# A change to a kernel

A Trainium2 kernel in raw Bass. Each change is traced through the code before it is run; then its result is given, and at the end why.

## The inputs

From the reference program:

~~~python
D_MODEL = 1024
BATCH = 1
SEQ = 256
DEPTH = 1
GRID_W = 64
CTX_LEN = 256
MLA_HEADS = 8
MLA_NOPE = 64
MLA_ROPE = 32
MLA_QK = MLA_NOPE + MLA_ROPE
MLA_V = 64
Q_LORA = 384
KV_LORA = 256
NA_HEADS = 8
NA_DIM = 64
NA_WIN_H = 8
NA_WIN_W = 16
MIX_WIDTH = MLA_HEADS * MLA_V + NA_HEADS * NA_DIM
Q_COLS = Q_LORA + NA_HEADS * NA_DIM
KV_COLS = KV_LORA + MLA_ROPE + 2 * NA_HEADS * NA_DIM
N_GROUPS = 4
EXPERTS_PER_GROUP = 4
N_EXPERTS = N_GROUPS * EXPERTS_PER_GROUP
TOP_K_IN_GROUP = 2
D_EXPERT = 512
Q_BLOCK = 128
ROPE_THETA = 10000.0
NORM_EPS = 1e-6
MASK_VALUE = -1e30
CHUNK = 64
MEM_LEN = 256
CONV_DIM = D_MODEL
CONV_WIDTH = 3
SB_HEADS = 16
SB_HEAD_DIM = 64
SB_DIM = SB_HEADS * SB_HEAD_DIM
SB_BLOCK = 128
X_HEADS = 4
X_HEAD_DIM = 256
X_DIM = X_HEADS * X_HEAD_DIM
N_BRANCH = 3
D_FF = 4 * D_MODEL
EPS = 1e-6
IN_SPLITS = [CONV_DIM, CONV_DIM, CONV_DIM, SB_DIM, SB_DIM, SB_DIM, X_DIM, N_BRANCH * D_MODEL]
IN_COLS = int(sum(IN_SPLITS))
_drawn_inputs = setup_inputs
def setup_inputs(seed=0):
    out = dict(first_inputs(seed))
    for name, value in second_inputs(seed + 1).items():
        if name != "x":
            out[name + "_2"] = value
    return out
def setup_inputs(seed=0):
    import zlib
    import numpy as np
    out = dict(_drawn_inputs(seed))
    spreads = {}
    factors = {'norm_attn_g': 8.0,
     'norm_ffn_g': 4.568,
     'q_a_norm_g': 8.0,
     'kv_a_norm_g': 8.0,
     'na_rel_bias': 4.199,
     'b_router_group': 7.813,
     'b_router_expert': 8.0,
     'g_mix_2': 2.999,
     'g_mem_2': 8.0,
     'q_norm_g_2': 8.0,
     'k_norm_g_2': 8.0,
     'g_mlp_2': 13.015}
    for name, (base, spread) in spreads.items():
        noise = np.random.default_rng([zlib.crc32(name.encode()), seed]).standard_normal(out[name].shape)
        drawn = base * np.exp(spread * noise) if base else spread * noise
        out[name] = __import__('jax').numpy.asarray(drawn.astype(out[name].dtype))
    for name, factor in factors.items():
        out[name] = (out[name] * factor).astype(out[name].dtype)
    return out
~~~

## The kernel

This version passes the check below. Parts that the changes do not touch are left out, as marked.

~~~python
import numpy as np
import concourse.bass as bass
from concourse import mybir
from contextlib import ExitStack
P = 128
D = 1024
KC = D // P
T = 256
TT = T // P
HEADS, NOPE, ROPE, VDIM = 8, 64, 32, 64
Q_LORA, KV_LORA = 384, 256
QC, KVC = Q_LORA // P, KV_LORA // P
NA_HEADS, NA_DIM = 8, 64
GRID_W, NA_WIN_H, NA_WIN_W = 64, 8, 16
EXPERTS, GROUPS, PER_GROUP, D_EXPERT = 16, 4, 4, 512
SB_HEADS, SB_DIM = 16, 64
X_HEADS, X_DIM = 4, 256
D_FF = 4096
SLABS = D_FF // D_EXPERT
EPS = 1e-6
MASKED = -1e30
UNIT = 2048
UNIT_COUNTS = [
# ... lines 24 to 36 left out
FIRST_UNIT, UNITS = {}, 0
# ... lines 38 to 40 left out
RAW, SPLIT = 4, 2
COL = {}
N_COLS = 0
# ... lines 44 to 48 left out
CONST = {}
N_CONST = 0
# ... lines 51 to 54 left out
ATT = 2 * (HEADS + NA_HEADS)
ATT_MLA = 2 * HEADS
LEAD = 3
XQ_AT = {g: (g - 1) // 2 for g in range(1, 2 * KC, 2)}
def plan_blocks():
# ... lines 60 to 69 left out
    r += [("q", j) for j in range(8)] + [("kn", j) for j in range(4)] + [("v", t) for t in range(4)]
    q += [("S", a) for a in range(ATT)]
    for a in range(ATT + 2):
        if a < ATT:
            r += [("PT", a)]
            if a % 2 == 0:
# ... lines 76 to 91 left out
    for g in range(SB_HEADS + 2):
# ... lines 93 to 96 left out
        if 1 <= g <= SB_HEADS:
            r += [("rc", g - 1)]
        if g >= 2 and g % 2 == 0:
            r += [("sbo", (g - 2) // 2)]
    for j in range(8):
# ... lines 102 to 116 left out
R_AT, Q_AT = plan_blocks()
# ... lines 118 to 131 left out
UNIT_END = unit_ends()
DOWNS_BEFORE = [sum(k is None for k in UNIT_END[:n + 1]) for n in range(UNITS)]
NORMS = {"ctx_x": (KC, 512, D), "qa": (QC, T, Q_LORA), "kva": (KVC, 512, KV_LORA), "mem": (KC, T, D),
# ... lines 135 to 142 left out
NORM_NAMES = list(NORMS)
def build_program(nc, weights, xcm_d, cols_d, const_d, bias_d, out_d):
    f32, f32r = mybir.dt.float32, mybir.dt.float32r
    ALU, ACT, AX = mybir.AluOpType, mybir.ActivationFunctionType, mybir.AxisListType
    with ExitStack() as ctx:
        def sb(name, shape, dt=f32):
            return ctx.enter_context(nc.sbuf_tensor(name, shape, dt))
        def sem(name):
            return ctx.enter_context(nc.semaphore(name))
        def chunks(ap, k):
            return ap.rearrange("p (k n) -> p k n", k=k)
# ... lines 154 to 173 left out
        def const(name):
            return consts[:, CONST[name]]
        def col(name, k=None):
            s = COL[name]
            return cols[:, s] if k is None else cols[:, s.start + k:s.start + k + 1]
# ... lines 179 to 209 left out
        R = [ctx.enter_context(nc.psum_tensor(f"r{i}", [P, 512], f32)) for i in range(4)]
        Q = [ctx.enter_context(nc.psum_tensor(f"q{i}", [P, 512], f32)) for i in range(4)]
# ... lines 212 to 247 left out
        def probs(a):
            return mla_probs[:, a % 2, :] if a < ATT_MLA else na_probs[:, a % 4, :]
        def r_bank(*key):
            return R[R_AT[key] % 4]
        def wait_full(e, *key):
            e.wait_ge(r_full[R_AT[key] % 4], R_AT[key] // 4 + 1)
            return R[R_AT[key] % 4]
        def wait_out(e, *key):
            e.wait_ge(r_out[R_AT[key] % 4], R_AT[key] // 4 + 1)
        def out_sem(*key):
            return r_out[R_AT[key] % 4]
        def wait_qfull(e, *key):
            e.wait_ge(q_full[Q_AT[key] % 4], Q_AT[key] // 4 + 1)
            return Q[Q_AT[key] % 4]
        def wait_qout(e, *key):
            e.wait_ge(q_out[Q_AT[key] % 4], Q_AT[key] // 4 + 1)
        def qout_sem(*key):
            return q_out[Q_AT[key] % 4]
        def norm_io(name):
            if name == "ctx_x":
                return full_k, h_hi, h_lo
            if name == "qa":
                return qa_f, qa_hi, qa_lo
            if name == "kva":
                return kva_f, kva_hi, kva_lo
            if name == "mem":
                return chunks(full[:, 2048:4096], KC), mem_hi, mem_lo
            return chunks(full[:, 0:2048], KC), half_hi, half_lo
        U = FIRST_UNIT
        MOE_B, MLP_B = R_AT[("moe", 0)], R_AT[("mlp", 0)]
# ... lines 278 to 300 left out
        def _(pool):
            step = [0]
            def link(ins):
                step[0] += 1
                ins.then_inc(pool_step, 1)
                pool.wait_ge(pool_step, step[0])
# ... lines 307 to 320 left out
            def gates(i, e):
                weight = comb_all[:, i * 2 + e, :]
                for f in range(4):
                    b = MOE_B + 8 * e + f
                    pool.wait_ge(cols_in, 32)
                    pool.wait_ge(r_out[b % 4], i * 4 + (b // 4 + 1))
                    nc.gpsimd.tensor_tensor(gate_f[:, f, :], gate_f[:, f, :], weight, ALU.mult)\
                        .then_inc(gated, 1)
# ... lines 329 to 331 left out
            def merge(branch, gate, gates, first=False):
                for j in range(KC):
                    wait_out(pool, branch, j)
                    wait_out(pool, gate, j)
                    if gate == "gate2" and j >= 4:
                        pool.wait_ge(gate2_done, j - 3)
                    if first:
# ... lines 339 to 348 left out
        def _(act):
            next_unit = [0]
            def split(n):
                act.wait_ge(raw_in[n % RAW], 16 * (n // RAW + 1))
                if n >= SPLIT and UNIT_END[n - SPLIT] is not None and UNIT_END[n - SPLIT][0] == "mod":
                    act.wait_ge(mod_filled, UNIT_END[n - SPLIT][1] + 1)
                elif n >= SPLIT and UNIT_END[n - SPLIT] in Q_AT:
                    wait_qfull(act, *UNIT_END[n - SPLIT])
                elif n >= SPLIT and UNIT_END[n - SPLIT] is not None:
                    wait_full(act, *UNIT_END[n - SPLIT])
                elif n >= SPLIT:
                    act.wait_ge(down_used, DOWNS_BEFORE[n - SPLIT])
                nc.scalar.activation(w_hi[:, n % SPLIT, :], raw[:, n % RAW, :], ACT.Copy).then_inc(hi_done, 1)
            def ahead(n):
                while next_unit[0] <= min(n + 1, UNITS - 1):
                    split(next_unit[0])
                    next_unit[0] += 1
            def mod_rows_out(u):
                if u >= 2:
                    wait_full(act, "mod", u - 2)
                act.wait_ge(mod_filled, u + 1)
                nc.scalar.activation(mod_rows[:, u % 2, :], r_bank("mod", u)[:, 0:T], ACT.Copy).then_inc(mod_copied, 1)
            def copy_out(dst, *key, w=T, func=ACT.Copy):
                b = wait_full(act, *key)
                nc.scalar.activation(dst, b[:, 0:w], func).then_inc(out_sem(*key), 1)
            def copy_out_q(dst, *key):
                b = wait_qfull(act, *key)
                nc.scalar.activation(dst, b[:, 0:T], ACT.Copy).then_inc(qout_sem(*key), 1)
            def root(name):
                _, w, feats = NORMS[name]
                b = wait_full(act, "ss", name)
                nc.scalar.activation(rt[:, NORM_NAMES.index(name) % 2, 0:w], b[:, 0:w], ACT.Sqrt, bias=const("eps"),
                                     scale=1.0 / feats).then_inc(out_sem("ss", name), 1)
# ... lines 382 to 389 left out
                            ins = nc.scalar.activation(hi[:, k, T * s:T * s + T], f[:, k, T * s:T * s + T],
                                                       ACT.Identity, bias=mod[:, shift, k, s:s + 1])
                    else:
                        ins = nc.scalar.activation(hi[:, k, :], f[:, k, :], ACT.Identity, bias=mod[:, shift, k, 0:1])
                    ins.then_inc(part_hi, 1)
            def square(name, k, src):
                nc.scalar.activation(norm_io(name)[0][:, k, :], src, ACT.Square).then_inc(squared, 1)
            act.wait_ge(cols_in, 32)
            nc.scalar.activation(cond_s[:, :], col("c"), ACT.Silu).then_inc(cond_step, 1)
            act.wait_ge(cond_step, 1)
            nc.scalar.activation(cond_hi.rearrange("p k (s n) -> p (k s) n", s=2),
                                 cond_s[:, :].unsqueeze(2).to_broadcast([P, 16, 64]), ACT.Copy).then_inc(cond_step, 1)
            nc.scalar.activation(wr_hi[:, :], col("w_r"), ACT.Copy).then_inc(cond_step, 1)
            for u in range(4):
                ahead(U["mod"] + u + 1)
                mod_rows_out(u)
            act.wait_ge(tokens_in, 32)
            for k in range(KC):
                nc.scalar.activation(full_k[:, k, 0:T], x[:, k, :], ACT.Square)
                nc.scalar.activation(full_k[:, k, T:512], c2[:, k, :], ACT.Square).then_inc(squared, 1)
            root("ctx_x")
            for u in range(4, 8):
                ahead(U["mod"] + min(u + 1, 7))
                mod_rows_out(u)
            upper("ctx_x", 0)
            act.wait_ge(part_lo, PART0["ctx_x"] + KC)
            for j in range(5):
                ahead(U["lat"] + j // 2)
                dst, w = (qlat[:, j, :], T) if j < 3 else (kvlat[:, j - 3, :], 512)
                copy_out(dst, "lat", j, w=w)
            ahead(U["lat"] + 3)
            for j in range(5):
                wait_out(act, "lat", j)
                if j < 3:
                    square("qa", j, qlat[:, j, :])
                else:
                    square("kva", j - 3, kvlat[:, j - 3, :])
            for j in range(4):
                ahead(U["naq"] + j // 2)
                copy_out(naq[:, j, :], "naq", j)
            for j in range(4):
                ahead(U["nak"] + j // 2)
                copy_out(nak[:, j, :], "nak", j, w=512)
            for u in range(2):
                for t in range(4):
                    ahead(U["nav"] + u)
                    copy_out(nav[:, t, T * u:T * u + T], "nav", u, t)
            root("qa")
            root("kva")
            upper("qa")
            upper("kva")
            for j in range(4):
                ahead(U["uq"])
                copy_out(qn[:, j, :], "q", j)
            ahead(U["ukv"])
            for j in range(4):
                copy_out(kn[:, j, :], "kn", j, w=512)
            for t in range(4):
                copy_out(vm[:, t, :], "v", t, w=512)
            ahead(U["mod2"] - 1)
            def exp_tile(a):
                act.wait_ge(negmax_ready, a + 1)
                if a < ATT_MLA:
                    if a >= 2:
                        wait_full(act, "PT", a - 2)
                    s = Q[Q_AT[("S", a)] % 4]
                    nc.scalar.activation(probs(a), s[:, :], ACT.Exp, bias=stat[:, 2 + a % 2:3 + a % 2],
                                         scale=(NOPE + ROPE) ** -0.5, accum_out=stat[:, 4 + a % 2:5 + a % 2])\
                        .then_inc(qout_sem("S", a), 1)
                else:
                    nc.scalar.activation(probs(a), probs(a), ACT.Exp,
                                         bias=stat[:, 2 + a % 2:3 + a % 2], accum_out=stat[:, 4 + a % 2:5 + a % 2])\
                        .then_inc(na_exp, 1)
            def turn_tile(a):
                h, t = a // 2, a % 2
                b = wait_full(act, "PT", a)
                if h >= 2 and h % 2 == 0:
                    act.wait_ge(first_head, h // 2)
                elif h >= 2:
                    wait_full(act, "O", (h - 2) // 2)
                nc.scalar.activation(probs_t[h % 2][:, :, P * t:P * t + P], chunks(b[:, :], 4), ACT.Copy)\
                    .then_inc(out_sem("PT", a), 1)
            def o_upper(c):
                b = wait_full(act, "O", c)
                nc.scalar.activation(half_hi[:, c, :], b[:, 0:T], ACT.Copy).then_inc(o_hi, 1)
            for a in range(ATT + 3):
                if a < ATT:
                    exp_tile(a)
                if a % 2 == 0 and 2 <= a <= ATT:
                    mod_rows_out(8 + (a - 2) // 2)
                if 1 <= a <= ATT:
                    turn_tile(a - 1)
                if a % 2 == 1 and a < ATT:
                    ahead(U["mod2"] + a // 2)
                if a % 4 == 2 and a >= 6:
                    o_upper((a - 6) // 4)
            ahead(U["wout"])
            act.wait_ge(mem_in, 16)
            for k in range(KC):
                square("mem", k, mem_x[:, k, :])
            ahead(U["wout"] + 1)
            root("mem")
            ahead(U["wout"] + 2)
            upper("mem")
            ahead(U["wout"] + 3)
            for k in range(KC):
                wait_out(act, "wout", k)
                square("ffn", k, x[:, k, :])
            ahead(U["mk"])
            for j in range(2):
                copy_out(xk[:, j, :], "mk", j)
            root("ffn")
            ahead(U["mk"] + 1)
            upper("ffn", 3)
            for j in range(2, 4):
                copy_out(xk[:, j, :], "mk", j)
            ahead(U["mk"] + 2)
            act.wait_ge(exp_in, 1)
            nc.scalar.activation(route[:, :, 32:40], route[:, :, 24:32], ACT.Exp).then_inc(exp_out, 1)
            for j in range(4, 7):
                copy_out(xk[:, j, :], "mk", j)
            copy_out_q(xk[:, 7, :], "mk", 7)
            ahead(U["moe"])
            for j in range(EXPERTS // 2):
                copy_out(comb_all[:, 2 * j:2 * j + 2, :].rearrange("p e n -> p (e n)"), "comb", j, w=512)
            def split_in_loop(i, units, downs, blocks, n):
                act.wait_ge(raw_in[n % RAW], i * (16 * units // RAW) + 16 * (n // RAW + 1))
                if UNIT_END[n - SPLIT] is None:
                    act.wait_ge(down_used, i * downs + DOWNS_BEFORE[n - SPLIT])
                else:
                    b = R_AT[UNIT_END[n - SPLIT]]
                    act.wait_ge(r_full[b % 4], i * (blocks // 4) + (b // 4 + 1))
                nc.scalar.activation(w_hi[:, n % SPLIT, :], raw[:, n % RAW, :], ACT.Copy).then_inc(hi_done, 1)
            def expert(i, e):
                for u in range(6):
                    for s in range(2):
                        if s == 1:
                            split_in_loop(i, 12, 4, 16, U["moe"] + 6 * e + u + SPLIT)
                        f = 2 * (u % 2) + s
                        b = MOE_B + 8 * e + 2 * u + s
                        if u < 2:
                            act.wait_ge(r_full[b % 4], i * 4 + (b // 4 + 1))
                            nc.scalar.activation(gate_f[:, f, :], R[b % 4][:, 0:T], ACT.Silu).then_inc(r_out[b % 4], 1)
                        elif u < 4:
                            act.wait_ge(r_out[b % 4], i * 4 + (b // 4 + 1))
                            nc.scalar.activation(hid_hi[:, f, :], hid_f[:, f, :], ACT.Copy).then_inc(hid_hi_s, 1)
            with act.Fori(0, EXPERTS // 2) as i:
                expert(i, 0)
                expert(i, 1)
            next_unit[0] = U["moe"] + 6 * EXPERTS + SPLIT
            def values_out(u):
                for t in range(TT):
                    copy_out(x_v[:, t, T * u:T * u + T], "mv", u, t)
            ahead(U["mv"])
            for k in range(KC):
                act.wait_ge(y_out, k + 1)
                square("final", k, x[:, k, :])
            values_out(0)
            ahead(U["mv"] + 1)
            values_out(1)
            root("final")
            ahead(U["mv"] + 2)
            for k in range(KC):
                act.wait_ge(scaled, CHUNK0["final"] + k + 1)
                square("mix", k, x[:, k, :])
            values_out(2)
            ahead(U["mv"] + 3)
            values_out(3)
            root("mix")
            upper("mix")
            def part_out(part, dst, func=ACT.Copy, merged_before=None, blocks=range(KC)):
                for j in blocks:
                    ahead(U[part] + j // 2)
                    if merged_before is not None:
                        act.wait_ge(merge_done, merged_before + j + 1)
                    copy_out(dst[:, j, :], part, j, func=func)
            part_out("c_h", buf_a)
            ahead(U["c_c"] + 3)
            for j in range(KC):
                ahead(U["c_b"] + j // 2)
                wait_out(act, "c_b", j)
# ... lines 571 to 581 left out
            for g in range(SB_HEADS + 2):
# ... lines 583 to 592 left out
                if g - 1 in XQ_AT:
                    j = XQ_AT[g - 1]
                    copy_out_q(xq[:, j, :], "xq", j)
                    if j % 2 == 1:
                        ahead(U["xq"] + j // 2 + 1)
                if g % 2 == 0 and g >= 4:
                    c = g // 2 - 2
                    b = wait_full(act, "sbo", c)
# ... lines 601 to 603 left out
            def head_square(src, j):
                nc.scalar.activation(x_sq[:, j, :], src[:, j, :], ACT.Square).then_inc(head_sq, 1)
            def head_root(key, h, which):
                b = wait_full(act, key, h)
                nc.scalar.activation(x_rt[which][:, h, :], b[:, 0:T], ACT.Sqrt, bias=const("eps"),
                                     scale=1.0 / X_DIM).then_inc(out_sem(key, h), 1)
# ... lines 610 to 626 left out
            for h in range(X_HEADS):
                act.wait_ge(x_negmax, h + 1)
                s = Q[Q_AT[("XS", h)] % 4]
                for t in range(TT):
                    if h >= 2 and t == 0:
                        wait_full(act, "XP", h - 2)
                    ins = nc.scalar.activation(x_p[:, h % 2, T * t:T * t + T], s[:, T * t:T * t + T], ACT.Exp,
# ... lines 634 to 661 left out
            def slab(i, last=False):
                for u in range(4):
                    for s in range(2):
                        if s == 1 and not (last and u >= 2):
                            split_in_loop(i, 4, 2, 4, U["mlp"] + u + SPLIT)
                        f = 2 * u + s
                        if u < 2:
                            b = MLP_B + f
                            act.wait_ge(r_full[b % 4], i + (b // 4 + 1))
                            nc.scalar.activation(gate_f[:, f, :], R[b % 4][:, 0:T], ACT.Relu).then_inc(gated, 1)
                            act.wait_ge(r_out[b % 4], i + (b // 4 + 1))
                            nc.scalar.activation(hid_hi[:, f, :], hid_f[:, f, :], ACT.Copy).then_inc(hid_hi_s, 1)
# ... lines 674 to 678 left out
        def _(dve):
            next_unit, step = [0], [0]
            def link(ins):
                step[0] += 1
                ins.then_inc(dve_step, 1)
                dve.wait_ge(dve_step, step[0])
            def split(n):
                dve.wait_ge(hi_done, n + 1)
                nc.vector.tensor_tensor(w_lo[:, n % SPLIT, :], raw[:, n % RAW, :], w_hi[:, n % SPLIT, :].bitcast(f32),
                                        ALU.subtract).then_inc(lo_done, 1)
            def ahead(n):
                while next_unit[0] <= min(n + 1, UNITS - 1):
                    split(next_unit[0])
                    next_unit[0] += 1
            def lower(dst, src, hi):
                return nc.vector.tensor_tensor(dst, src, hi.bitcast(f32), ALU.subtract)
            def scale_and_split(name, src, gain_of, shift=None):
# ... lines 696 to 700 left out
                for k in range(kc + 1):
                    if k < kc and name == "ctx_x":
                        for s in range(2):
                            ins = nc.vector.scalar_tensor_tensor(
# ... lines 705 to 707 left out
                    elif k < kc:
                        dst = x[:, k, :] if name == "final" else f[:, k, :]
                        nc.vector.scalar_tensor_tensor(out=dst, in0=src[:, k, :], scalar=gain_of(k), in1=r,
                                                       op0=ALU.mult, op1=ALU.mult).then_inc(scaled, 1)
                    if k >= 1 and name != "final":
                        j = k - 1
                        dve.wait_ge(part_hi, PART0[name] + j + 1)
# ... lines 715 to 719 left out
                                ins = nc.vector.scalar_tensor_tensor(
                                    out=lo[:, j, c], in0=f[:, j, c], scalar=mod[:, shift, j, s:s + 1],
                                    in1=hi[:, j, c].bitcast(f32), op0=ALU.add, op1=ALU.subtract)
                        else:
                            ins = nc.vector.scalar_tensor_tensor(
                                out=lo[:, j, :], in0=f[:, j, :], scalar=mod[:, shift, j, 0:1],
                                in1=hi[:, j, :].bitcast(f32), op0=ALU.add, op1=ALU.subtract)
                        ins.then_inc(part_lo, 1)
            def mod_out(u):
                g, k = u // 4, 2 * (u % 4)
                b = wait_full(dve, "mod", u)
                bias = col("b_mod")[:, 2 * u:2 * u + 2].unsqueeze(2).to_broadcast([P, 2, 2])
                nc.vector.tensor_tensor(mod[:, g, k:k + 2, :], chunks(b[:, T:T + 4], 2), bias, ALU.add)\
                    .then_inc(out_sem("mod", u), 1)
            def gains(which, g, name):
                for u in range(4 * g, 4 * g + 4):
                    wait_out(dve, "mod", u)
                gb = col(name).unsqueeze(2).to_broadcast([P, KC, 2])
                link(nc.vector.scalar_tensor_tensor(out=gain[:, which, :, :], in0=mod[:, g, :, :], scalar=1.0, in1=gb,
                                                    op0=ALU.add, op1=ALU.mult))
            dve.wait_ge(cond_step, 2)
            lower(cond_lo.rearrange("p k (s n) -> p (k s) n", s=2),
                  cond_s[:, :].unsqueeze(2).to_broadcast([P, 16, 64]),
                  cond_hi.rearrange("p k (s n) -> p (k s) n", s=2)).then_inc(cond_ready, 1)
            dve.wait_ge(cond_step, 3)
            lower(wr_lo[:, :], col("w_r"), wr_hi[:, :]).then_inc(cond_ready, 1)
            for u in range(8):
                ahead(U["mod"] + min(u + 1, 7))
                mod_out(u)
            gains(0, 1, "attn_g")
            scale_and_split("ctx_x", None, None, 0)
            ahead(U["lat"] + 3)
            b = wait_full(dve, "lat", 5)
            nc.vector.tensor_tensor(kr, b[:, :], const("cos"), ALU.mult).then_inc(out_sem("lat", 5), 1)
            b = wait_full(dve, "lat", 6)
            nc.vector.tensor_tensor(rot, b[:, :], const("sin"), ALU.mult).then_inc(out_sem("lat", 6), 1)
            wait_out(dve, "lat", 5)
            wait_out(dve, "lat", 6)
            nc.vector.tensor_tensor(kr, kr, rot, ALU.add).then_inc(kr_ready, 1)
            for part in ("naq", "nak", "nav"):
                ahead(U[part] + 1)
            scale_and_split("qa", qlat, lambda k: col("q_a_g", k))
            scale_and_split("kva", kvlat, lambda k: col("kv_a_g", k))
            ahead(U["uq"] + 1)
            for j in range(2):
                b = wait_full(dve, "q", 4 + j)
                nc.vector.tensor_tensor(qr[:, j, :], b[:, 0:T], const("cos")[:, 0:T], ALU.mult)\
                    .then_inc(out_sem("q", 4 + j), 1)
            for j in range(2):
                b = wait_full(dve, "q", 6 + j)
                nc.vector.tensor_tensor(rot[:, T * j:T * j + T], b[:, 0:T], const("sin")[:, 0:T], ALU.mult)\
                    .then_inc(out_sem("q", 6 + j), 1)
            for j in range(2):
                wait_out(dve, "q", 4 + j)
                wait_out(dve, "q", 6 + j)
                nc.vector.tensor_tensor(qr[:, j, :], qr[:, j, :], rot[:, T * j:T * j + T], ALU.add)\
                    .then_inc(qr_ready, 1)
            ahead(U["ukv"])
            def tile_max(a):
                b = wait_qfull(dve, "S", a)
                mx, nm = stat[:, a % 2:a % 2 + 1], stat[:, 2 + a % 2:3 + a % 2]
                if a < ATT_MLA:
                    link(nc.vector.reduce_max(mx, b[:, :], AX.X))
                    nc.vector.tensor_scalar(nm, mx, -(NOPE + ROPE) ** -0.5, None, ALU.mult).then_inc(negmax_ready, 1)
                else:
                    if a == ATT_MLA:
                        dve.wait_ge(biased, 2)
                    p = probs(a)
                    if a >= ATT_MLA + 4:
                        wait_full(dve, "PT", a - 4)
                    nc.vector.scalar_tensor_tensor(out=p[:, 0:T], in0=b[:, 0:T], scalar=NA_DIM ** -0.5,
                                                   in1=na_bias[a % 2][:, a // 2 - HEADS, :], op0=ALU.mult, op1=ALU.add)
                    nc.vector.tensor_scalar(p[:, T:512], b[:, T:512], NA_DIM ** -0.5, None, ALU.mult)\
                        .then_inc(qout_sem("S", a), 1)
                    wait_qout(dve, "S", a)
                    link(nc.vector.reduce_max(mx, p, AX.X))
                    nc.vector.tensor_scalar(nm, mx, -1.0, None, ALU.mult).then_inc(negmax_ready, 1)
            def tile_scale(a):
                if a < ATT_MLA:
                    wait_qout(dve, "S", a)
                else:
                    dve.wait_ge(na_exp, a - ATT_MLA + 1)
                s, p = stat[:, 4 + a % 2:5 + a % 2], probs(a)
                link(nc.vector.reciprocal(s, s))
                nc.vector.tensor_scalar(p, p, s, None, ALU.mult).then_inc(probs_ready, 1)
            for a in range(ATT + 3):
                if a % 2 == 1 and 3 <= a <= ATT + 1:
                    mod_out(8 + (a - 3) // 2)
                if a < ATT:
                    tile_max(a)
                if 1 <= a <= ATT:
                    tile_scale(a - 1)
                if a % 4 == 2 and a >= 6:
                    c = (a - 6) // 4
                    dve.wait_ge(o_hi, c + 1)
                    b = wait_full(dve, "O", c)
                    lower(half_lo[:, c, :], b[:, 0:T], half_hi[:, c, :]).then_inc(out_sem("O", c), 1)
                if a % 2 == 0 and 2 <= a <= ATT:
                    ahead(U["mod2"] + a // 2 - 1)
            gains(1, 4, "ffn_g")
            for j in range(KC):
                if j == 4:
                    ahead(U["wout"] + 2)
                    scale_and_split("mem", mem_x, lambda k: col("mem_g", k))
                ahead(U["wout"] + j // 2)
                b = wait_full(dve, "wout", j)
                nc.vector.scalar_tensor_tensor(out=x[:, j, :], in0=b[:, 0:T], scalar=mod[:, 2, j, 0:1], in1=x[:, j, :],
                                               op0=ALU.mult, op1=ALU.add).then_inc(out_sem("wout", j), 1)
            for j in range(KC):
                wait_out(dve, "wout", j)
            ahead(U["mk"])
            scale_and_split("ffn", x, lambda k: gain[:, 1, k, 0:1], 3)
            ahead(U["mk"] + 2)
            def rv(lo, w):
                return route[:, :, lo:lo + w]
            def wide(ap, w):
                return ap.to_broadcast([P, TT, w])
            prio = const("prio").unsqueeze(1).to_broadcast([P, TT, 4])
            def largest(val, mx, eq, one):
                link(nc.vector.reduce_max(mx, val, AX.X))
                link(nc.vector.tensor_tensor(eq, val, wide(mx, 4), ALU.is_equal))
                link(nc.vector.tensor_tensor(eq, eq, prio, ALU.mult))
                link(nc.vector.reduce_max(rv(120, 1), eq, AX.X))
                link(nc.vector.tensor_tensor(one, eq, wide(rv(120, 1), 4), ALU.is_equal))
            logits, g_hot, g_max = rv(0, 20), rv(48, 4), rv(121, 1)
            e_sel, e_max, hot1, hot2, top1, top2 = rv(52, 4), rv(122, 1), rv(56, 4), rv(60, 4), rv(123, 1), rv(124, 1)
            scr, comb = rv(64, 16), rv(80, 16)
            b = wait_full(dve, "logits")
            nc.vector.tensor_tensor(logits, chunks(b[:, 0:40], TT), col("b_r").unsqueeze(1).to_broadcast([P, TT, 20]),
                                    ALU.add).then_inc(out_sem("logits"), 1)
            wait_out(dve, "logits")
            largest(rv(0, 4), g_max, rv(100, 4), g_hot)
            for g in range(GROUPS):
                link(nc.vector.tensor_tensor(scr[:, :, 4 * g:4 * g + 4], rv(4 + 4 * g, 4), wide(g_hot[:, :, g:g + 1], 4),
                                             ALU.mult))
            link(nc.vector.reduce_sum(e_sel, scr.rearrange("p t (g e) -> p t e g", g=GROUPS), AX.X))
            link(nc.vector.reduce_max(e_max, e_sel, AX.X))
            link(nc.vector.tensor_tensor(rv(24, 4), rv(0, 4), wide(g_max, 4), ALU.subtract))
            nc.vector.tensor_tensor(rv(28, 4), e_sel, wide(e_max, 4), ALU.subtract).then_inc(exp_in, 1)
            dve.wait_ge(exp_out, 1)
            sums = rv(40, 2)
            link(nc.vector.reduce_sum(sums, rv(32, 8).rearrange("p t (s e) -> p t s e", s=2), AX.X))
            link(nc.vector.reciprocal(sums, sums))
            prob, prob2 = rv(104, 4), rv(108, 4)
            link(nc.vector.tensor_tensor(prob, rv(36, 4), wide(rv(41, 1), 4), ALU.mult))
            largest(prob, top1, rv(100, 4), hot1)
            link(nc.vector.scalar_tensor_tensor(out=prob2, in0=hot1, scalar=-2.0, in1=prob, op0=ALU.mult, op1=ALU.add))
            largest(prob2, top2, rv(100, 4), hot2)
            link(nc.vector.tensor_tensor(hot1, hot1, wide(top1, 4), ALU.mult))
            link(nc.vector.tensor_tensor(hot2, hot2, wide(top2, 4), ALU.mult))
            link(nc.vector.tensor_tensor(hot1, hot1, hot2, ALU.add))
            link(nc.vector.tensor_tensor(top1, top1, top2, ALU.add))
            link(nc.vector.reciprocal(top1, top1))
            link(nc.vector.tensor_tensor(hot1, hot1, wide(top1, 4), ALU.mult))
            link(nc.vector.tensor_tensor(hot1, hot1, wide(rv(40, 1), 4), ALU.mult))
            for g in range(GROUPS):
                ins = nc.vector.tensor_tensor(comb[:, :, 4 * g:4 * g + 4], hot1, wide(g_hot[:, :, g:g + 1], 4), ALU.mult)
            ins.then_inc(comb_ready, 1)
            ahead(U["moe"])
            def split_in_loop(i, units, n):
                dve.wait_ge(hi_done, i * units + (n + 1))
                nc.vector.tensor_tensor(w_lo[:, n % SPLIT, :], raw[:, n % RAW, :], w_hi[:, n % SPLIT, :].bitcast(f32),
                                        ALU.subtract).then_inc(lo_done, 1)
            def expert(i, e):
                for u in range(6):
                    for s in range(2):
                        f = 2 * (u % 2) + s
                        b = MOE_B + 8 * e + 2 * u + s
                        if 2 <= u < 4:
                            dve.wait_ge(gated, i * 8 + (4 * e + f + 1))
                            dve.wait_ge(r_full[b % 4], i * 4 + (b // 4 + 1))
                            nc.vector.tensor_tensor(hid_f[:, f, :], R[b % 4][:, 0:T], gate_f[:, f, :], ALU.mult)\
                                .then_inc(r_out[b % 4], 1)
                        if s == 1:
                            split_in_loop(i, 12, U["moe"] + 6 * e + u + SPLIT)
                        if 2 <= u < 4:
                            dve.wait_ge(hid_hi_s, i * 8 + (4 * e + f + 1))
                            lower(hid_lo[:, f, :], hid_f[:, f, :], hid_hi[:, f, :]).then_inc(hid_lo_s, 1)
            with dve.Fori(0, EXPERTS // 2) as i:
# ... lines 899 to 934 left out
            for g in range(SB_HEADS + 2):
                if 2 <= g < SB_HEADS + 2:
                    h = g - 2
                    b = wait_full(dve, "rc", h)
                    if h >= 2 and h % 2 == 0:
                        dve.wait_ge(first_head, HEADS + h // 2)
                    elif h >= 2:
# ... lines 942 to 955 left out
                if 1 <= g <= SB_HEADS:
                    h = g - 1
                    dve.wait_ge(z_ln, h + 1)
                    nc.vector.scalar_tensor_tensor(out=spl[:, h % 2, :], in0=zm[:, h % 2, :], scalar=0.0,
                                                   in1=lnb[:, h % 2, :], op0=ALU.max, op1=ALU.add).then_inc(z_sp, 1)
                if g % 2 == 0 and g >= 4:
                    c = g // 2 - 2
                    dve.wait_ge(o_hi, HEADS + c + 1)
                    b = wait_full(dve, "sbo", c)
                    lower(other_lo[:, c, :], b[:, 0:T], other_hi[:, c, :]).then_inc(out_sem("sbo", c), 1)
                if g - 2 in XQ_AT and XQ_AT[g - 2] % 2 == 1:
                    ahead(U["xq"] + XQ_AT[g - 2] // 2 + 1)
            ahead(U["sb_out"])
# ... lines 969 to 972 left out
            def head_scale(key, dst, which, g, h):
                wait_out(dve, key, h)
                link(nc.vector.reciprocal(x_rt[which][:, h, :], x_rt[which][:, h, :]))
                for c in range(2):
                    nc.vector.scalar_tensor_tensor(out=dst[:, 2 * h + c, :], in0=dst[:, 2 * h + c, :],
                                                   scalar=col(g, c), in1=x_rt[which][:, h, :],
                                                   op0=ALU.mult, op1=ALU.mult).then_inc(head_scaled, 1)
# ... lines 980 to 987 left out
            def x_scale(h):
                wait_qout(dve, "XS", h)
                link(nc.vector.reciprocal(stat[:, 12:14], stat[:, 12:14]))
                for t in range(TT):
                    p = x_p[:, h % 2, T * t:T * t + T]
                    ins = nc.vector.tensor_scalar(p, p, stat[:, 12 + t:13 + t], None, ALU.mult)
                ins.then_inc(x_probs, 1)
            def x_lower(h):
                dve.wait_ge(xo_hi, h + 1)
                b = wait_full(dve, "XO", h)
                lower(other_lo[:, 2 * h:2 * h + 2, :], chunks(b[:, :], 2), other_hi[:, 2 * h:2 * h + 2, :])\
                    .then_inc(out_sem("XO", h), 1)
# ... lines 1000 to 1020 left out
            def slab(i, last=False):
                for u in range(4):
                    for s in range(2):
                        f = 2 * u + s
                        if u < 2:
# ... lines 1026 to 1028 left out
                            nc.vector.tensor_tensor(hid_f[:, f, :], R[b % 4][:, 0:T], gate_f[:, f, :], ALU.mult)\
                                .then_inc(r_out[b % 4], 1)
                        if s == 1 and not (last and u >= 2):
                            split_in_loop(i, 4, U["mlp"] + u + SPLIT)
                        if u < 2:
# ... lines 1034 to 1044 left out
        def _(pe):
            mm = nc.tensor.matmul
            filled, q_filled = [0], [0]
            def open_block(*key):
                n = filled[0]
                assert R_AT[key] == n, (key, n)
                filled[0] += 1
                if n >= 4:
                    pe.wait_ge(r_out[n % 4], n // 4)
                return R[n % 4]
            def full_sem(*key):
                return r_full[R_AT[key] % 4]
            def open_q(*key):
                n = q_filled[0]
                assert Q_AT[key] == n, (key, n)
                q_filled[0] += 1
                if n >= 4:
                    pe.wait_ge(q_out[n % 4], n // 4)
                return Q[n % 4]
            def w_part(n, at, w=P):
                return w_hi[:, n % SPLIT, at:at + w], w_lo[:, n % SPLIT, at:at + w]
            def three(out, left, right, start, stop, group=True):
                (lh, ll), (rh, rl) = left, right
                mm(out, lh, rh, start=start, stop=False, skip_group_check=not group)
                mm(out, lh, rl, start=False, stop=False, skip_group_check=not group)
                return mm(out, ll, rh, start=False, stop=stop, skip_group_check=not group)
            def t_block(key, n, at, kc, hi, lo, w=T, ready=None):
                b = open_q(*key) if key in Q_AT else open_block(*key)
                for k in range(kc):
                    if ready is not None:
                        ready(k)
                    ins = three(b[:, 0:w], w_part(n, at + k * P), (hi[:, k, 0:w], lo[:, k, 0:w]), k == 0, k == kc - 1)
                ins.then_inc(q_full[Q_AT[key] % 4] if key in Q_AT else full_sem(*key), 1)
            def after_norm(name):
                return lambda k: pe.wait_ge(part_lo, PART0[name] + k + 1)
            def product(part, hi, lo, w=T, ready=None, blocks=range(KC)):
                for j in blocks:
                    n = U[part] + j // 2
                    if j % 2 == 0:
                        pe.wait_ge(lo_done, n + 1)
                    t_block((part, j), n, (j % 2) * KC * P, KC, hi, lo, w, ready if j == 0 else None)
            def rows(part, hi, lo, units, tiles):
                for u in units:
                    n = U[part] + u
                    pe.wait_ge(lo_done, n + 1)
                    for t in range(tiles):
                        b = open_block(part, u, t)
                        for k in range(KC):
                            c = slice(P * t, P * t + P)
                            ins = three(b[:, 0:T], (hi[:, k, c], lo[:, k, c]), w_part(n, k * T, T), k == 0, k == KC - 1)
                        ins.then_inc(full_sem(part, u, t), 1)
            def sum_squares(name):
                kc, w, _ = NORMS[name]
                b = open_block("ss", name)
                for k in range(kc):
                    pe.wait_ge(squared, CHUNK0[name] + k + 1)
                    ins = mm(b[:, 0:w], ones, norm_io(name)[0][:, k, :], start=(k == 0), stop=(k == kc - 1))
                ins.then_inc(full_sem("ss", name), 1)
            def mod_unit(u):
                n = U["mod"] + u if u < 8 else U["mod2"] + u - 8
                pe.wait_ge(lo_done, n + 1)
                b = open_block("mod", u)
                for k in range(KC):
                    ins = three(b[:, 0:T], (cond_hi[:, k, :], cond_lo[:, k, :]), w_part(n, k * T, T), k == 0, k == KC - 1)
                ins.then_inc(mod_filled, 1)
            def mod_turn(u):
                pe.wait_ge(mod_copied, u + 1)
                b = r_bank("mod", u)
                for m in range(2):
                    ins = mm(b[:, T + 2 * m:T + 2 * m + 2], mod_rows[:, u % 2, P * m:P * m + P], ident[:, 0:P:64],
                             start=True, stop=True)
                ins.then_inc(full_sem("mod", u), 1)
# ... lines 1117 to 1151 left out
            def scores(a):
                h, q = a // 2, slice(P * (a % 2), P * (a % 2) + P)
                b = open_q("S", a)
                if a < ATT_MLA:
                    n_, r_ = slice(64 * (h % 2), 64 * (h % 2) + 64), slice(32 * (h % 4), 32 * (h % 4) + 32)
                    mm(b[:, :], qn[n_, h // 2, q], kn[n_, h // 2, :], start=True, stop=False)
                    ins = mm(b[:, :], qr[r_, h // 4, q], kr[r_, :], start=False, stop=True)
                else:
                    h -= HEADS
                    n_ = slice(64 * (h % 2), 64 * (h % 2) + 64)
                    ins = mm(b[:, :], naq[n_, h // 2, q], nak[n_, h // 2, :], start=True, stop=True)
                ins.then_inc(q_full[Q_AT[("S", a)] % 4], 1)
            def weigh_values(h):
                v = vm if h < HEADS else nav
                b = open_block("O", h // 2) if h % 2 == 0 else r_bank("O", h // 2)
                wait_out(pe, "PT", 2 * h)
                wait_out(pe, "PT", 2 * h + 1)
                hv, ph = (h % HEADS) * VDIM, 64 * (h % 2)
                for kt in range(4):
                    ins = mm(b[ph:ph + 64, 0:T], v[:, kt, hv:hv + VDIM], probs_t[h % 2][:, kt, :],
                             start=(kt == 0), stop=(kt == 3))
                ins.then_inc(first_head if h % 2 == 0 else full_sem("O", h // 2), 1)
# ... lines 1174 to 1180 left out
            for a in range(LEAD):
                scores(a)
            for a in range(ATT + 2):
                if a + LEAD < ATT:
                    scores(a + LEAD)
                if a < ATT:
                    pe.wait_ge(probs_ready, a + 1)
                    b = open_block("PT", a)
# ... lines 1189 to 1191 left out
                    if a % 2 == 0:
                        mod_unit(8 + a // 2)
                if a % 2 == 1 and a >= 3:
                    weigh_values((a - 3) // 2)
                if a % 2 == 1 and a < ATT:
                    mod_turn(8 + a // 2)
            def after_heads(k):
                wait_out(pe, "O", k)
# ... lines 1200 to 1223 left out
            def clear_y():
                for m in range(4):
                    mm(Q[m][:, :], ident, zero.to_broadcast([P, 512]), start=True, stop=False, skip_group_check=True)
            def close_y():
                for m in range(4):
                    mm(Q[m][:, :], ident, zero.to_broadcast([P, 512]), start=False, stop=True, skip_group_check=True)\
                        .then_inc(y_full, 1)
            def hidden_unit(n, u, i, units, blocks, b0):
                pe.wait_ge(lo_done, i * units + (n + 1))
                for s in range(2):
                    b = b0 + s
                    pe.wait_ge(r_out[b % 4], i * (blocks // 4) + b // 4)
                    for k in range(KC):
                        ins = three(R[b % 4][:, 0:T], w_part(n, (s * KC + k) * P), (half_hi[:, k, :], half_lo[:, k, :]),
                                    k == 0, k == KC - 1)
                    ins.then_inc(r_full[b % 4], 1)
            def down_unit(n, u, i, units, hid, h0):
                pe.wait_ge(lo_done, i * units + (n + 1))
                for c in range(2):
                    f = 2 * u + c
                    pe.wait_ge(hid_lo_s, i * hid + (h0 + f + 1))
                    for m in range(KC):
                        ins = three(Q[m // 2][:, T * (m % 2):T * (m % 2) + T], w_part(n, (c * KC + m) * P),
                                    (hid_hi[:, f, :], hid_lo[:, f, :]), False, False, group=False)
                ins.then_inc(down_used, 1)
# ... lines 1249 to 1271 left out
            def z_scores(h):
                ph, c = slice(64 * (h % 2), 64 * (h % 2) + 64), h // 2
                b = open_q("z", h)
                mm(b[:, 0:256], buf_b[ph, c, 0:P], buf_a[ph, c, :], start=True, stop=True)
                mm(b[:, 256:384], buf_b[ph, c, P:T], buf_a[ph, c, P:T], start=True, stop=True)\
                    .then_inc(q_full[Q_AT[("z", h)] % 4], 1)
            def later_keys(h):
                pe.wait_ge(z_sp, h + 1)
                b, s = open_block("rc", h), spl[:, h % 2, :]
                mm(b[:, 0:128], tri, s[:, 0:128], start=True, stop=True)
                mm(b[:, 128:256], tri, s[:, 128:256], start=True, stop=False)
                mm(b[:, 128:256], ones, s[:, 256:384], start=False, stop=True)
                mm(b[:, 256:384], tri, s[:, 256:384], start=True, stop=True)\
                    .then_inc(full_sem("rc", h), 1)
            def sb_values(h):
                pe.wait_ge(z_exp, h + 1)
                b = open_block("sbo", h // 2) if h % 2 == 0 else r_bank("sbo", h // 2)
                ph, hv = slice(64 * (h % 2), 64 * (h % 2) + 64), slice(SB_DIM * h, SB_DIM * h + SB_DIM)
                mm(b[ph, 0:128], sb_v[:, 0, hv], att[:, h % 2, 0:128], start=True, stop=True)
                mm(b[ph, 128:256], sb_v[:, 0, hv], att[:, h % 2, 128:256], start=True, stop=False)
                mm(b[ph, 128:256], sb_v[:, 1, hv], att[:, h % 2, 256:384], start=False, stop=True)\
                    .then_inc(first_head if h % 2 == 0 else full_sem("sbo", h // 2), 1)
# ... lines 1294 to 1307 left out
            def head_squares(key, before, h):
                pe.wait_ge(head_sq, before + 2 * h + 2)
                b = open_block(key, h)
                for c in range(2):
                    ins = mm(b[:, 0:T], ones, x_sq[:, 2 * h + c, :], start=(c == 0), stop=(c == 1))
                ins.then_inc(full_sem(key, h), 1)
# ... lines 1314 to 1322 left out
            def x_scores(h):
                b = open_q("XS", h)
                for t in range(TT):
                    for c in range(2):
                        ins = mm(b[:, T * t:T * t + T], xq[:, 2 * h + c, P * t:P * t + P], xk[:, 2 * h + c, :],
                                 start=(c == 0), stop=(c == 1))
                ins.then_inc(q_full[Q_AT[("XS", h)] % 4], 1)
# ... lines 1330 to 1369 left out
def constants():
# ... lines 1371 to 1391 left out
    inside = np.tile(inside, (2, 4)).astype(np.float32)
# ... lines 1393 to 1397 left out
def in_blocks(w, per_unit=2):
    k, n = w.shape
    b = w.reshape(k // P, P, n // P, P).transpose(2, 1, 0, 3).reshape(n // P, P, k)
    units = -(-len(b) // per_unit)
    out = np.zeros((units, P, UNIT), w.dtype)
    for j in range(len(b)):
        u, s = divmod(j, per_unit)
        out[u, :, s * k:(s + 1) * k] = b[j]
    return out
def in_rows(w):
    k, n = w.shape
    return w.reshape(k // P, P, n // T, T).transpose(2, 1, 0, 3).reshape(n // T, P, UNIT)
def in_down(w):
    k, n = w.shape
    return w.reshape(k // (2 * P), 2, P, n).transpose(0, 2, 1, 3).reshape(k // (2 * P), P, UNIT)
def by_feature(v):
    return v.reshape(-1, P).T
def kernel(**inputs):
# ... lines 1416 to 1429 left out
    def cut(n):
        return w2[:, n * D:(n + 1) * D]
# ... lines 1432 to 1441 left out
    weights = np.concatenate([
        wm[:8],
        in_blocks(np.concatenate([w_in[:, :Q_LORA], w_in[:, q_cols:q_cols + KV_LORA], np.tile(k_rope, (1, 4)),
                                  np.tile(k_rope[:, swapped], (1, 4))], axis=1)),
# ... lines 1446 to 1458 left out
    cols = np.concatenate(
# ... lines 1460 to 1462 left out
        + [by_feature(a["b_mod"][0]), cond, router.reshape(KC, P, 20).transpose(1, 0, 2).reshape(P, 160),
           np.tile(b_router, (P, 1))], axis=1)
# ... lines 1465 to 1473 left out
    args = [nc.dram_tensor(n, v.shape, mybir.dt.from_np(v.dtype), kind="ExternalInput").ap() for n, v in arrays.items()]
    out = nc.dram_tensor("out_features", (P, KC, T), mybir.dt.float32, kind="ExternalOutput").ap()
# ... lines 1476 to 1480 left out
~~~

## The check

Each version is built for the chip and then run in the instruction-level simulator with its race detector on. The run must end, and the outputs must be finite and agree with the reference within bounds. A version can fail by a data race, a semaphore race, a deadlock, NaN or inf, wrong values, a read of memory that it has not written, or a refusal by the build. The simulator fills memory that was never written with NaN and refuses most reads of bytes that still belong to an earlier tile.

## Change 1, to the kernel above

~~~diff
--- before.py
+++ after.py
@@ -472,7 +472,7 @@
             def o_upper(c):
                 b = wait_full(act, "O", c)
                 nc.scalar.activation(half_hi[:, c, :], b[:, 0:T], ACT.Copy).then_inc(o_hi, 1)
-            for a in range(ATT + 3):
+            for a in range(ATT + 4):
                 if a < ATT:
                     exp_tile(a)
                 if a % 2 == 0 and 2 <= a <= ATT:
@@ -481,8 +481,8 @@
                     turn_tile(a - 1)
                 if a % 2 == 1 and a < ATT:
                     ahead(U["mod2"] + a // 2)
-                if a % 4 == 2 and a >= 6:
-                    o_upper((a - 6) // 4)
+                if a % 4 == 3 and a >= 7:
+                    o_upper((a - 7) // 4)
             ahead(U["wout"])
             act.wait_ge(mem_in, 16)
             for k in range(KC):
@@ -802,15 +802,15 @@
                 s, p = stat[:, 4 + a % 2:5 + a % 2], probs(a)
                 link(nc.vector.reciprocal(s, s))
                 nc.vector.tensor_scalar(p, p, s, None, ALU.mult).then_inc(probs_ready, 1)
-            for a in range(ATT + 3):
+            for a in range(ATT + 4):
                 if a % 2 == 1 and 3 <= a <= ATT + 1:
                     mod_out(8 + (a - 3) // 2)
                 if a < ATT:
                     tile_max(a)
                 if 1 <= a <= ATT:
                     tile_scale(a - 1)
-                if a % 4 == 2 and a >= 6:
-                    c = (a - 6) // 4
+                if a % 4 == 3 and a >= 7:
+                    c = (a - 7) // 4
                     dve.wait_ge(o_hi, c + 1)
                     b = wait_full(dve, "O", c)
                     lower(half_lo[:, c, :], b[:, 0:T], half_hi[:, c, :]).then_inc(out_sem("O", c), 1)
~~~

### Trace

1. The hunks, in order.
   - ACT attention loop: `range(ATT + 3)` becomes `range(ATT + 4)`.
   - ACT: `o_upper(c)` moves from a = 4c+6 to a = 4c+7. It reads O's R bank, writes `half_hi[:, c, :]` and increments `o_hi`.
   - DVE loop: the same range change.
   - DVE: the `lower` for O moves to a = 4c+7. It waits on `o_hi` and on `r_full`, writes `half_lo[:, c, :]` and increments `out_sem("O", c)`, an `r_out`.

2. Trip counts. ATT = 2·(8+8) = 32. The old triggers were a = 6, 10, ..., 34, eight values giving c = 0..7. The new ones are a = 7, 11, ..., 35, and `range(36)` includes 35. Both engines still handle c = 0..7 once each, so no `o_hi` or `r_out` increment is lost.

3. Other bodies at the extra trip a = 35. On ACT `exp_tile`, `turn_tile`, `mod_rows_out` and `ahead` are all bounded by ATT. On DVE `mod_out` is bounded by `a <= ATT + 1`, and 35 exceeds 33. Only the moved body runs.

4. Who holds the R banks around O? PE's order is printed and `assert R_AT[key] == n` pins it to the plan. At a = 4c+3, PE opens PT(4c+3), then `weigh_values(2c)` opens O c, because h is even. At a = 4c+4 it opens PT(4c+4) and `mod_unit(8 + a // 2)` opens a mod block. At a = 4c+5 it opens PT(4c+5); `weigh_values(2c+1)` reuses O's bank through `r_bank`. At a = 4c+6 it opens PT(4c+6).

5. With O c at index n: PT(4c+4) is n+1, mod is n+2, PT(4c+5) is n+3, PT(4c+6) is n+4. So PT(4c+6) lies in O c's bank. `open_block` has `pe.wait_ge(r_out[n % 4], n // 4)`, which for PT(4c+6) needs every earlier block of that bank released, O c included. Each block gives one increment, and the next one after O's on that bank would be PT(4c+6)'s own, so nothing can stand in for it.

6. For c = 0: O 0 is filled by `weigh_values(1)` at PE a = 5, and PT 6 needs O 0's release. That release is DVE's `lower(...)`, preceded by `dve.wait_ge(o_hi, 1)`, which only ACT's `o_upper(0)` raises.

7. ACT order, old: at a = 6, `exp_tile(6)`, `mod_rows_out(10)`, `turn_tile(5)`, then `ahead` is skipped and `o_upper(0)` runs. PT 6 was first awaited by `turn_tile(6)` at a = 7, after `o_upper(0)`.

8. ACT order, new: at a = 7, `exp_tile(7)` waits for `negmax_ready` 8 and PT 5. Then `turn_tile(6)` executes `b = wait_full(act, "PT", 6)`. Only afterwards come `ahead` and `o_upper(0)`.

9. Can that PT 6 wait pass? PE must fill PT 6. At a = 6 PE issues `scores(9)`, waits for `probs_ready` 7, then `open_block("PT", 6)` blocks on O 0's release. DVE reaches a = 7, runs `tile_max(7)` and `tile_scale(6)`, then waits for `o_hi` 1. ACT is in `turn_tile(6)`, waiting for `r_full` of PT 6. The ring is closed: ACT on PE, PE on DVE, DVE on ACT.

10. Could something else escape it? The waits are in the three engines' own instruction streams, and no other printed code raises `o_hi` at this stage or releases O 0's bank. The hidden lines after `open_block("PT", a)` come after the blocked wait in PE's stream, so they cannot fill PT 6.

11. Does an earlier stop pre-empt this? `exp_tile(6)` needs PT 4 (n+1), and `turn_tile(5)` needs PT 5 (n+3); neither shares O 0's bank. mod 10 at n+2 is filled at PE a = 4 and turned at a = 5; ACT's `mod_rows_out(10)` at a = 6 is for that unit.
   PE's `mod_turn(10)` waits for `mod_copied` 11 at PE a = 5, and ACT supplies it at a = 6 before `turn_tile(5)`; ACT's waits inside are on mod 8, long turned, and on `mod_filled` 11, raised by `mod_unit(10)` at PE a = 4. These close, so c = 0 is reached.

12. Memory side: `half_hi` and `half_lo` slices keep the same writers and the `o_hi` order between them. Later readers wait through `wait_out(pe, "O", k)`. No race arises from the move itself.

13. Weighing: the trips and memory order hold, but O 0's bank is needed by PT 6 before ACT will copy O 0 out. The three-way wait is fixed by program order on every schedule. The forecast is a deadlock at a = 7 of the attention loop.

Verdict before the run: it deadlocks (chance of passing: 2 in 100).

### Result

The version deadlocked.

~~~text
DeadlockException: Deadlock detected!
simulate(): machine quiescent with 13 timeline(s) still parked — deadlock:
  Core 0: PE waits for ACT, ACT waits for PE.
  The program has branches, so an instruction said to be still to come may never run.
  Core 0: PE is stuck at I-4559 (Matmult, kernel.py:1190): r_out0 (Sem115) is 14 and must be >= 15. ACT I-587 (Activation, kernel.py:470) would add 1, but comes 1 instruction after I-586, where ACT is stuck; 63 more instructions would add to it.
  Core 0: ACT is stuck at I-586 (EventSemaphore, just before kernel.py:470): r_full0 (Sem111) is 15 and must be >= 16. PE I-4562 (Matmult, kernel.py:1190) would add 1, but comes 3 instructions after I-4559, where PE is stuck; 61 more instructions would add to it.
  Core 0: PL is stuck at I-142 (DMACopy, kernel.py:320): r_full1 (Sem112) is 15 and must be >= 27. PE I-4607 (Matmult, kernel.py:1114) would add 1, but comes 42 instructions after I-4559, where PE is stuck; 61 more instructions would add to it.
  Core 0: DVE is stuck at I-2036 (EventSemaphore, just before kernel.py:694): o_hi (Sem146) is 0 and must be >= 1. ACT I-592 (Activation, kernel.py:474) would add 1, but comes 4 instructions after I-586, where ACT i
~~~

## Trying a fix

Step 9 found this ring: PE holds PT 6 at `r_out0` 14 of 15, ACT's `turn_tile(6)` waits at `r_full0` 15 of 16, and DVE waits at `o_hi` 0 of 1 in a message cut there. ACT must run `o_upper` before `turn_tile`, still at a = 4c+7.

~~~diff
--- before.py
+++ after.py
@@ -478,10 +478,10 @@
                 if a % 2 == 0 and 2 <= a <= ATT:
                     mod_rows_out(8 + (a - 2) // 2)
+                if a % 4 == 3 and a >= 7:
+                    o_upper((a - 7) // 4)
                 if 1 <= a <= ATT:
                     turn_tile(a - 1)
                 if a % 2 == 1 and a < ATT:
                     ahead(U["mod2"] + a // 2)
-                if a % 4 == 3 and a >= 7:
-                    o_upper((a - 7) // 4)
             ahead(U["wout"])
             act.wait_ge(mem_in, 16)
~~~

At a = 4c+7, `exp_tile` needs only PT 4c+5 or DVE's `tile_max`, both ahead of the blocked bank. `o_upper(c)` then reads O c, filled at PE's a = 4c+5, and DVE can release it for PT 4c+6. `mod_turn(10 + 2c)` needs only ACT's previous trip. Counts stay at eight, and each bank's next fill still follows DVE's release. The remaining risk is a dependency in left-out lines. Chance of passing: 95 in 100.

The patched version passed the check.

The pass confirms that the ring is gone; the patched version was not run on a chip. The patch cures the fault and keeps trip 4c+7, but `o_upper` no longer follows `turn_tile` there: on ACT only `exp_tile` now separates it from its old place. No run tested either engine's move alone. The forecast's "only PT 4c+5 or DVE's `tile_max`" is inexact: MLA tiles wait for both. By the printed lines, `o_upper` put back at the end of trip 4c+6 would also come before the wait for PT 4c+6.

## Why change 1 failed

The deciding rule comes from the code: an engine's stream is sequential, and `open_block` waits for the release of the block four earlier. A step that leads to that release may therefore not follow, in its own engine's stream, a wait for the block that reuses the bank. Before the change `o_upper(c)` closed trip 4c+6, one trip ahead of `turn_tile(4c+6)`. The same waits would hang a chip (not run).

The trace in hindsight. The forecast of a deadlock at a = 7 was right. Steps 5, 8 and 9 decided it, and they hold. Step 2's count holds too: c = 0..7 on both engines, at trips 7 to 35.

Step 10 touched the left-out lines after `open_block("PT", a)`; the message places PE's stuck matmul at line 1190, among them. The ACT instruction that it names for `r_out0`, I-587, is PT 6's own release, which step 5 ruled out as a stand-in; the missing one is O 0's, by DVE, which the message shows waiting for `o_hi`. The patched version leaves DVE's `lower` where the change put it and passes, so that place is sound together with the reordered ACT trip. No second fault showed.

To carry over. When a drain of a rotating PSUM bank moves later in one engine's loop, find the block that reuses that bank and check that this engine does not wait for that block, or for anything that comes only after it, before the drain's own step, including a step that only lets another engine release the bank.
